# A change to a kernel

A Trainium2 kernel in Tile. Each change is traced through the code before it is run; then its result is given, and at the end why.

## The inputs

From the reference program:

~~~python
D_MODEL = 1024
BATCH = 1
SEQ = 1024
DEPTH = 1
D_MIX = D_MODEL
D_CONV = D_MIX // 2
CONV_GROUPS = 8
D_GLA = D_MIX - D_CONV
GLA_HEADS = 4
HEAD_V = D_GLA // GLA_HEADS
HEAD_K = HEAD_V // 2
D_GLA_K = GLA_HEADS * HEAD_K
GATE_RANK = 16
GATE_NORMALIZER = 16.0
CHUNK = 64
D_FF = 2816
CONV_WIDTH = 3
EPS = 1e-6
SPLIT_SIZES = (D_CONV, D_CONV, D_CONV,
               D_GLA_K, D_GLA_K, D_GLA, D_GLA,
               GATE_RANK, GATE_RANK)
D_IN = sum(SPLIT_SIZES)
kernel_name = "hybrid_shortconv_gla_convffn_encoder"
_drawn_inputs = setup_inputs
def setup_inputs(seed: int = 0) -> dict:
    key = jax.random.key(seed)
    ks = jax.random.split(key, 20)
    f32 = jnp.float32
    nrm = lambda k, shape, scale: jax.random.normal(k, shape, f32) * scale
    gain = lambda k, shape: 1.0 + 0.05 * jax.random.normal(k, shape, f32)
    return {
        "x": jax.random.normal(ks[0], (BATCH, SEQ, D_MODEL), f32),
        "norm_mix_pre": gain(ks[1], (DEPTH, D_MODEL)),
        "norm_mix_post": gain(ks[2], (DEPTH, D_MODEL)),
        "norm_ffn_pre": gain(ks[3], (DEPTH, D_MODEL)),
        "norm_ffn_post": gain(ks[4], (DEPTH, D_MODEL)),
        "w_in": nrm(ks[5], (DEPTH, D_MODEL, D_IN), D_MODEL ** -0.5),
        "conv_a": nrm(ks[6], (DEPTH, CONV_WIDTH, D_CONV), CONV_WIDTH ** -0.5),
        "gate_up_fwd": nrm(ks[7], (DEPTH, GATE_RANK, D_GLA_K), GATE_RANK ** -0.5),
        "gate_bias_fwd": nrm(ks[8], (DEPTH, D_GLA_K), 0.1),
        "gate_up_bwd": nrm(ks[9], (DEPTH, GATE_RANK, D_GLA_K), GATE_RANK ** -0.5),
        "gate_bias_bwd": nrm(ks[10], (DEPTH, D_GLA_K), 0.1),
        "gla_head_norm": gain(ks[11], (DEPTH, HEAD_V)),
        "w_out": nrm(ks[12], (DEPTH, D_MIX, D_MODEL), D_MIX ** -0.5),
        "w_up": nrm(ks[13], (DEPTH, D_MODEL, 2 * D_FF), D_MODEL ** -0.5),
        "conv_ffn": nrm(ks[14], (DEPTH, CONV_WIDTH, 2 * D_FF), CONV_WIDTH ** -0.5),
        "w_down": nrm(ks[15], (DEPTH, D_FF, D_MODEL), D_FF ** -0.5),
    }
def setup_inputs(seed=0):
    import zlib
    import numpy as np
    out = dict(_drawn_inputs(seed))
    spreads = {}
    factors = {'gate_bias_fwd': 4.621, 'gate_bias_bwd': 4.306}
    for name, (base, spread) in spreads.items():
        noise = np.random.default_rng([zlib.crc32(name.encode()), seed]).standard_normal(out[name].shape)
        drawn = base * np.exp(spread * noise) if base else spread * noise
        out[name] = jnp.asarray(drawn.astype(out[name].dtype))
    for name, factor in factors.items():
        out[name] = (out[name] * factor).astype(out[name].dtype)
    return out
~~~

## The kernel

This version passes the check below. Parts that the changes do not touch are left out, as marked.

~~~python
from contextlib import ExitStack
import concourse.bass as bass
import concourse.tile as tile
from concourse import mybir
from concourse.masks import make_identity
from concourse._compat import with_exitstack
F32 = mybir.dt.float32
F32R = mybir.dt.float32r
I32 = mybir.dt.int32
AF = mybir.ActivationFunctionType
ALU = mybir.AluOpType
PSUM = bass.MemoryType.PSUM
DRAM = bass.MemoryType.DRAM
P = 128
D = 1024
L = 1024
KT = D // P
NT = L // P
HALF = 512
HEADS = 4
DK = 64
DV = 128
CH = 64
NC = L // CH
RANK = 16
FF = 2816
NFC = FF // P
EPS = 1e-6
O_GB, O_GC, O_GV, O_Q, O_K, O_V, O_GO, O_LR = 0, 512, 1024, 1536, 1792, 2048, 2560, 3072
VR = 544
VH = VR // 2
NQ = NFC // 2
NG = -(-NFC // 4)
N_IDLE = 26
# ... lines 35 to 55 left out
):
# ... lines 57 to 63 left out
    edge = ctx.enter_context(tc.tile_pool(name="edge", bufs=1, side="right"))
    edge.tile([P, 56], F32, tag="fill", name="fill_r")
    cpool = ctx.enter_context(tc.tile_pool(name="cpool", bufs=1))
    actp = ctx.enter_context(tc.tile_pool(name="actp", bufs=4))
    ypool = ctx.enter_context(tc.tile_pool(name="ypool", bufs=8))
    wpool = ctx.enter_context(tc.tile_pool(name="wpool", bufs=6))
    rawp = ctx.enter_context(tc.tile_pool(name="rawp", bufs=3))
    psp = ctx.enter_context(tc.tile_pool(name="psp", bufs=4, space=PSUM))
    dramp = ctx.enter_context(tc.tile_pool(name="dramp", bufs=8, space=DRAM))
    def ps_tile(name):
        return psp.tile([P, 1024], F32, tag="ps", name=name)
    def act_tile(name):
        return actp.tile([P, KT, HALF], F32R, tag="act", name=name)
    wu_d = dramp.tile([P, 4, 4, HALF], F32, tag="wud", name="wud", bufs=1)
    wu_p = {c: dramp.tile([P, 4, 4, P], F32, tag="wup", name=f"wup{c}", bufs=2) for c in (4, 5)}
    wd_d = [dramp.tile([P, 4, HALF], F32, tag="wdd", name=f"wdd{q}", bufs=NQ) for q in range(NQ)]
    def row_tile(name):
        return ypool.tile([P, D], F32, tag="y", name=name)
    def up_begin(k, tile, after):
        t = [tile(f"wu{k}{x}").rearrange("p (a n) -> p a n", a=2) for x in "gv"]
        for c, w in zip((0, FF), t):
            if after is not None:
                nc.gpsimd.tensor_copy(w[:, 0, 0:1], after)
            load = nc.gpsimd.dma_start(out=w, in_=w_up[:, k::4, c : c + HALF])
        loads.append(load)
        return t
    def block_sums(ag, av):
        nc.gpsimd.tensor_add(av[:, 1], av[:, 0], av[:, 1])
        nc.gpsimd.tensor_sub(av[:, 0], ag[:, 0], av[:, 0])
        nc.gpsimd.tensor_sub(ag[:, 0], av[:, 1], ag[:, 0])
        nc.gpsimd.tensor_sub(ag[:, 1], ag[:, 1], ag[:, 0])
    def up_end(k, ag, av):
        block_sums(ag, av)
        nc.gpsimd.dma_start(out=wu_d[:, 1:3, k, :], in_=av)
        nc.gpsimd.dma_start(out=wu_d[:, 0:4:3, k, :], in_=ag)
    def pair_begin(c, tile, after):
        t = [tile(f"wp{c}{x}") for x in "gv"]
        for o, w in zip((c, NFC + c), t):
            if after is not None:
                nc.gpsimd.tensor_copy(w[:, 0:1], after)
            v = w.rearrange("p (k n) -> p k n", n=P)
            for ks in (slice(0, 4), slice(4, KT)):
                load = nc.gpsimd.dma_start(out=v[:, ks], in_=w_up[:, ks, o * P : (o + 1) * P])
        loads.append(load)
        return [w.rearrange("p (a n) -> p a n", a=2) for w in t]
    def pair_end(c, ag, av):
        block_sums(ag, av)
        nc.gpsimd.dma_start(out=wu_p[c][:, 1:3].rearrange("p a k n -> p a (k n)"), in_=av)
        nc.gpsimd.dma_start(out=wu_p[c][:, 0:4:3].rearrange("p a k n -> p a (k n)"), in_=ag)
    def down_begin(q, tile, after):
        w1, w2 = (tile(f"wd{2 * q + i}r") for i in range(2))
        for i, w in enumerate((w1, w2)):
            if after is not None:
                nc.gpsimd.tensor_copy(w[:, 0:1], after)
            load = nc.gpsimd.dma_start(out=w, in_=w_down[(2 * q + i) * P : (2 * q + i + 1) * P, :])
        loads.append(load)
        return w1, w2
    def down_end(q, w1, w2):
        lo, hi = slice(0, HALF), slice(HALF, D)
        nc.gpsimd.tensor_sub(w1[:, lo], w1[:, hi], w1[:, lo])
        nc.gpsimd.tensor_sub(w1[:, hi], w2[:, hi], w1[:, hi])
        nc.gpsimd.tensor_sub(w2[:, hi], w2[:, hi], w1[:, lo])
        nc.gpsimd.tensor_sub(w2[:, lo], w2[:, lo], w2[:, hi])
        for i, w in enumerate((w1, w2)):
            nc.gpsimd.dma_start(out=wd_d[q][:, 2 * i : 2 * i + 2, :].rearrange("p a t -> p (a t)"), in_=w)
    def border_tile(name):
        return wpool.tile([P, D], F32R, tag="w", name=name).bitcast(F32)
    def late_tile(name):
        return sp.tile([P, D], F32, tag="r", name=name)
# ... lines 133 to 135 left out
    def side(tile=row_tile, after=None, ahead=0):
        if jobs:
            begin, end, i = jobs.pop(0)
            begun.append((end, i, begin(i, tile, after)))
        while len(begun) > ahead:
            end, i, t = begun.pop(0)
            with tc.issue_after(loads[-1].ins) if ahead else ExitStack():
                end(i, *t)
    NPB = 21
    eps = cpool.tile([P, 1], F32, tag="eps", name="eps")
    prm = cpool.tile([P, P + NPB], F32, tag="prm", name="prm")
    ident = cpool.tile([P, P], F32, tag="ident", name="ident")
    make_identity(nc, ident)
    nc.vector.memset(eps, EPS)
    small = ctx.enter_context(tc.tile_pool(name="small", bufs=4))
    small.tile([P, 32], F32, tag="fill", name="fill_l", bufs=1)
    pinned = [False]
    def keep(ins):
        return tc.keep_in_program_order(ins) if pinned[0] else ins
    def rstd_of(ss, width, rest=None):
        n = ss.shape[1]
        v = small.tile([P, n], F32, tag=f"rv{n}", name="rv", bufs=4 if n == 1 else 2)
        a = small.tile([P, n], F32, tag=f"rs{n}", name="rs", bufs=4 if n == 1 else 2)
        t = small.tile([P, n], F32, tag=f"rt{n}", name="rt", bufs=4 if n == 1 else 2)
        bias = eps[:, 0:1] if rest is None else rest
        keep(nc.scalar.activation(a, ss, AF.Ln, bias=bias, scale=1.0 / width))
        keep(nc.vector.tensor_scalar(v, ss, 1.0 / width, bias, op0=ALU.mult, op1=ALU.add))
        keep(nc.scalar.activation(a, a, AF.Exp, scale=-0.5))
        if n == 1:
            keep(nc.vector.scalar_tensor_tensor(t, a, v[:, 0:1], a, op0=ALU.mult, op1=ALU.mult))
        else:
            nc.vector.tensor_mul(t, a, a)
            nc.vector.tensor_mul(t, t, v)
        keep(nc.vector.tensor_scalar(t, t, -0.5, 1.5, op0=ALU.mult, op1=ALU.add))
        keep(nc.vector.tensor_mul(a, a, t))
        return a
    def gain_tile(pool, g, name, bufs):
        t = pool.tile([P, D], F32, tag=name, name=name, bufs=bufs)
        nc.sync.dma_start(out=t, in_=g[0:1, :].broadcast_to([P, D]))
        return t
    def split_weight(raw, shape, name, pool=None, tag="w"):
        pool = pool or wpool
        hi = pool.tile(shape, F32R, tag=tag, name=name + "h")
        lo = pool.tile(shape, F32R, tag=tag, name=name + "l")
        nc.scalar.copy(hi, raw)
        nc.vector.tensor_sub(lo, raw, hi.bitcast(F32))
        return hi, lo
    def load_cols(pieces, name):
        n = sum(w for _, _, w in pieces)
        raw = rawp.tile([P, KT, n], F32, tag="raw", name=name + "r")
        o = 0
        for src, c0, w in pieces:
            nc.sync.dma_start(out=raw[:, :, o : o + w], in_=src[:, :, c0 : c0 + w])
            o += w
        return split_weight(raw, [P, KT, n], name)
    def act_table(name):
        tc.keep_in_program_order(nc.scalar.preload_act_table_set(name))
    def feature_chunk_halves(w, act, name, apart=False):
        wh, wl = w
        ps = ps_tile(name)
# ... lines 196 to 208 left out
    def feature_chunk(w, act, name):
        wh, wl = w
        ps = ps_tile(name)
        o = [ps[:, hf * HALF : (hf + 1) * HALF] for hf in range(2)]
        for k in range(KT):
            for a, wt in ((0, wh), (1, wh), (0, wl)):
                for hf in range(2):
                    nc.tensor.matmul(o[hf], wt[:, k, :], act[hf][a][:, k, :], start=(k == 0 and wt is wh and a == 0),
                                     stop=(k == KT - 1 and wt is wl))
            if between:
                between.pop(0)()
        return ps
# ... lines 221 to 238 left out
    def transpose_split(h, act, t, name, parts=1):
        for _ in transpose_steps(h, act, t, name, parts):
            pass
    hT = [(act_tile(f"hTh{i}"), act_tile(f"hTl{i}")) for i in range(2)]
    mix = ExitStack()
    gp = mix.enter_context(tc.tile_pool(name="gp", bufs=1))
    V = [gp.tile([P, HEADS * DV], F32, tag=f"V{t}", name=f"V{t}") for t in range(NT)]
    lrT = gp.tile([96, L], F32R, tag="lrT", name="lrT")
    up96 = gp.tile([96, HEADS, P], F32R, tag="up96", name="up96")
    gates = ExitStack()
    tp = gates.enter_context(tc.tile_pool(name="tp", bufs=1, side="right"))
    yT = [None] * KT
    def split(hi, lo, src):
        nc.scalar.copy(hi, src)
        nc.vector.tensor_sub(lo, src, hi.bitcast(F32))
    def product(o, a, b, start):
        (ah, al), (bh, bl) = a, b
        for k in range(4):
            for q, (w, m) in enumerate(((ah, bh), (ah, bl), (al, bh))):
                nc.tensor.matmul(o, w[:, k, :], m[:, k, :], start=start and k == 0 and q == 0, stop=k == 3 and q == 2,
                                 skip_group_check=True)
    def bank(name):
        return ps_tile(name)[:, 0:HALF]
    g_sums = [None] * 4
    g_last = [None] * 2
    def gate_sums(i, ps):
        sl = slice(i * P, (i + 1) * P)
        if i % 2 == 0:
            g_last[i // 2] = row_tile(f"gl{i}").rearrange("p (i k t) -> p i k t", i=2, t=P)
        last = g_last[i // 2][:, i % 2]
        g_sums[i] = row_tile(f"gs{i}").rearrange("p (k t) -> p k t", t=P)
        t3, t2 = g_sums[i][:, 0:4], g_sums[i][:, 4:8]
        nc.scalar.copy(last, ps[:, 4:8, :])
        nc.vector.tensor_sub(t3, last, ps[:, 0:4, :])
        nc.vector.tensor_add(t2, t3, hT[0][0][:, 0:4, sl].bitcast(F32))
        nc.vector.tensor_add(t2, t2, hT[0][1][:, 0:4, sl].bitcast(F32))
    def gate_sum_1(i):
        last = g_last[i // 2][:, i % 2]
        nc.vector.tensor_sub(last, last, g_sums[i][:, 4:8])
        return last
    def gate_sum_4(i):
        sl = slice(i * P, (i + 1) * P)
        t4 = g_sums[i][:, 4:8]
        nc.gpsimd.tensor_sub(t4, hT[0][0][:, 4:8, sl].bitcast(F32), t4)
        nc.gpsimd.tensor_add(t4, t4, hT[0][1][:, 4:8, sl].bitcast(F32))
        return t4
    def gate_block(pool, n, src):
        v = pool.tile([P, KT, HALF], F32R, tag="t", name=f"gt{n}").rearrange("p (a k) t -> p a k t", a=2)
        for i in range(4):
            sl = slice(i * P, (i + 1) * P)
            split(v[:, 0, :, sl], v[:, 1, :, sl], src(i))
        return v[:, 0], v[:, 1]
    def gate_load(c):
        raw = rawp.tile([P, KT, P], F32, tag="raw", name=f"go{c}r")
        nc.sync.dma_start(out=raw, in_=w_in[:, :, O_GO + c * P : O_GO + (c + 1) * P])
        return raw
    def gate_operand(raw, shape, name):
        h, l = (wpool.tile(shape, F32R, tag="w", name=f"{name}{x}") for x in "hl")
        split(h, l, raw)
        return h, l
    def gate_weights(p, rg):
        h, l = gate_operand(rg, [P, KT, P], f"go{p}")
        return (h[:, 0:4], l[:, 0:4]), (h[:, 4:8], l[:, 4:8])
    def gate_tiles(p, names):
        return [wpool.tile([P, KT, P], F32R, tag="w", name=f"gs{p}{x}") for x in names]
    def gate_sums_w(rg, rv, w):
        split(w[:, 0], w[:, 1], rv[:, 4:8])
        block_sums(*(r.rearrange("p (a k) n -> p a (k n)", a=2) for r in (rg, rv)))
        return {"a22": (w[:, 0], w[:, 1])}
    def gate_operands(s, rg, rv, tiles):
        for raw, (h, l), names in zip((rg, rv), tiles, (("s2", "s4"), ("s3", "s1"))):
            split(h, l, raw)
            for a, name in enumerate(names):
                s[name] = h[:, 4 * a : 4 * a + 4], l[:, 4 * a : 4 * a + 4]
    act_table("natural_log_exp_and_others")
    with ExitStack() as n1:
        np_ = n1.enter_context(tc.tile_pool(name="np", bufs=2))
        xts = [np_.tile([P, D], F32, tag="x", name=f"x{t}", bufs=4) for t in range(NT)]
        lr96 = np_.tile([P, NT, 96], F32R, tag="lr96", name="lr96", bufs=1)
        def load_x(t):
            nc.sync.dma_start(out=xts[t], in_=x[t * P : (t + 1) * P, :])
        def load_vr(i):
            pool = rawp if i < 3 else np_
            raw = pool.tile([P, 2, VR], F32, tag="raw", name=f"vr{i}r", bufs=3 if i < 3 else 1)
            nc.sync.dma_start(out=raw[:, :, 0:512], in_=w_in[:, 2 * i : 2 * i + 2, O_V : O_V + 512])
            nc.sync.dma_start(out=raw[:, :, 512:VR], in_=w_in[:, 2 * i : 2 * i + 2, O_LR : O_LR + 32])
            return raw
# ... lines 326 to 332 left out
        stk = np_.tile([P, 2, P], F32, tag="stk", name="stk", bufs=1)
# ... lines 334 to 341 left out
        def vr_tiles(i):
            pool = wpool if i < 3 else np_
            return [pool.tile([P, 2, VR], F32R, tag="w", name=f"vr{i}{c}") for c in "hl"]
        vrw = [vr_tiles(i) for i in range(4)]
        def split_hi(i):
            keep(nc.scalar.copy(vrw[i][0], vraw[i]))
        def split_lo(i):
            keep(nc.vector.tensor_sub(vrw[i][1], vraw[i], vrw[i][0].bitcast(F32)))
        def norm_stats(t):
            hs[t] = h = np_.tile([P, D], F32, tag="h", name=f"h{t}")
            ss = small.tile([P, 1], F32, tag="ss", name=f"ss{t}")
            keep(nc.scalar.activation(h, xts[t], AF.Square, accum_out=ss))
            return rstd_of(ss, D)
        def norm_scale(t, rs, parts=1):
            for i in range(parts):
                r = slice(i * D // parts, (i + 1) * D // parts)
                keep(nc.vector.scalar_tensor_tensor(hs[t][:, r], xts[t][:, r], rs[:, 0:1], g1[:, r],
                                                    op0=ALU.mult, op1=ALU.mult))
# ... lines 360 to 378 left out
        def take(it, n):
            for _ in range(n):
                next(it, None)
        pinned[0] = True
        idle = ps_tile("idle")[:, 0:P]
        for _ in range(N_IDLE):
            keep(nc.tensor.transpose(idle, ident, ident))
        rs = norm_stats(0)
        norm_scale(0, rs, 2)
        split_hi(0)
        split_lo(0)
# ... lines 390 to 407 left out
        order = [(k, i) for i in (0, 2, 1) for k in range(KT)]
        for t in range(1, NT):
            pv = proj_v(t, order)
            if t == 1:
                take(pv, 12)
            if t + 2 < NT:
                norm_scale(t + 2, norm_stats(t + 2))
            if t + 1 < NT:
                transpose_split(hs[t + 1], hT, t + 1, f"tx{t + 1}")
            if t + 3 < NT:
                load_x(t + 3)
            take(pv, 25)
            if t == 2:
                pinned[0] = False
            if t == 2:
                side(after=hs[t][:, 0:1])
# ... lines 424 to 428 left out
        t4 = [gate_sum_4(i) for i in range(4)]
        early = ps_tile("pga")
        pa = [early[:, p * HALF : (p + 1) * HALF] for p in range(2)]
        b1 = tuple(x[:, 0:4] for x in hT[0]), tuple(x[:, 4:8] for x in hT[0])
        cv = [row_tile(f"yT{5 + 2 * p}") for p in range(2)]
        for p in range(2):
            product(pa[p], a[p][0], b1[0], True)
        for p in range(2):
            copied = nc.scalar.copy(cv[p][:, 0:HALF], pa[p])
        pp = ps_tile("pprm")
        nc.tensor.transpose(pp[:, 0:P], stk[:, 0, :], ident)
        nc.tensor.transpose(pp[:, P : P + NPB], stk[0:NPB, 1, :], ident[0:NPB, 0:NPB])
        prm_in = nc.vector.tensor_copy(prm, pp[:, 0 : P + NPB])
        pt = ps_tile("plr")
        for t in range(NT):
            nc.tensor.transpose(pt[0:96, t * P : (t + 1) * P], lr96[:, t, :].bitcast(F32), ident)
        nc.vector.tensor_copy(lrT, pt[0:96, :])
        up_raw = np_.tile([32, HEADS, P], F32, tag="upraw", name="upraw", bufs=1)
        nc.gpsimd.memset(up_raw, 0.0)
        nc.sync.dma_start(out=up_raw[0:RANK, :, 0:DK], in_=gate_up_fwd[0].rearrange("r (h d) -> r h d", d=DK))
        nc.sync.dma_start(out=up_raw[RANK : 2 * RANK, :, DK:P], in_=gate_up_bwd[0].rearrange("r (h d) -> r h d", d=DK))
        with tc.issue_after(prm_in.ins):
            nc.vector.tensor_copy(up96[0:32], up_raw)
            nc.vector.tensor_copy(up96[32:64], up_raw)
            nc.vector.tensor_sub(up96[64:96], up_raw, up96[0:32].bitcast(F32))
    tp2 = gates.enter_context(tc.tile_pool(name="tp2", bufs=3, side="right"))
    for p in range(2):
        product(pa[p], a[p][1], b1[1], False)
    with tc.issue_after(copied.ins):
        qk0 = load_cols([(w_in, O_Q, DK), (w_in, O_K, DK)], "qk0")
    ps_qk0 = feature_chunk(qk0, hT, "pqk0")
    w = rawp.tile([P, 2, 4, P], F32R, tag="raw", name="gv0")
# ... lines 461 to 463 left out
    gT[1] = gate_block(tp2, 1, lambda i: t1[i])
    lo, hi = slice(0, HALF), slice(HALF, L)
    cg = [row_tile(f"yT{4 + 2 * p}") for p in range(2)]
    for p in range(2):
        nc.scalar.copy(cg[p][:, lo], pa[p])
    gT[3] = gate_block(tp2, 3, lambda i: g_sums[i][:, 0:4])
    gT[4] = gate_block(tp2, 4, lambda i: t4[i])
    gT[5] = tuple(x[:, 4:8] for x in hT[1])
    for p in range(2):
        w = gs[p]
        pb, pc = bank(f"pgb{p}"), bank(f"pgc{p}")
        product(pb, w["s2"], gT[2], True)
        nc.vector.tensor_add(cg[p][:, hi], cv[p][:, lo], pb)
        product(pc, w["s1"], gT[1], True)
        added = nc.vector.tensor_add(cv[p][:, hi], cv[p][:, lo], pc)
        if p == 0:
            rg, rv = gate_load(2), gate_load(3)
            w1 = wpool.tile([P, 2, 4, P], F32R, tag="w", name="gv1")
            with tc.issue_after(added.ins):
                gs.append(gate_sums_w(rg, rv, w1))
        product(pb, w["s3"], gT[3], False)
        added = nc.vector.tensor_add(cv[p][:, hi], cv[p][:, hi], pb)
        if p == 0:
            tiles = gate_tiles(1, ("2h", "2l")), gate_tiles(1, ("3h", "3l"))
            with tc.issue_after(added.ins):
                gate_operands(gs[1], rg, rv, tiles)
        product(pc, w["s4"], gT[5], False)
        nc.vector.tensor_add(cg[p][:, hi], cg[p][:, hi], pc)
        product(pb, w["a22"], gT[4], False)
        nc.vector.tensor_add(cv[p][:, lo], cv[p][:, lo], pb)
        yT[4 + 2 * p], yT[5 + 2 * p] = cg[p], cv[p]
    gates.close()
    gp = mix.enter_context(tc.tile_pool(name="gp2", bufs=1))
    def ffn_tap(t, r):
        return prm[:, t * 44 + r : t * 44 + r + 1]
    def conv_tap(t, r):
        return prm[:, 132 + t * 4 + r : 132 + t * 4 + r + 1]
    g_head = prm[:, 144:145]
    def gate_bias(h):
        return prm[:, 145 + h : 146 + h]
    mask = gp.tile([P, 2, CH], I32, tag="mask", name="mask")
    rst = gp.tile([P, NC, CH], F32, tag="rst", name="rst")
    rstv = rst.rearrange("p c i -> p (c i)")
    Am = gp.tile([P, 2, HALF], F32, tag="Am", name="Am")
    nc.gpsimd.memset(rst, 1.0)
    nc.gpsimd.memset(rst[0:DK, :, 0:1], 0.0)
    nc.gpsimd.memset(rst[DK:P, :, CH - 1 : CH], 0.0)
    mtmp = Am.rearrange("p a i -> p (a i)")[:, 0 : 2 * CH].rearrange("p (a i) -> p a i", a=2)
    nc.gpsimd.memset(mtmp, 1.0)
    for hf in range(2):
        r = slice(hf * CH, (hf + 1) * CH)
        nc.gpsimd.affine_select(out=mtmp[r, 0, :], in_=mtmp[r, 0, :], pattern=[[1, CH]], base=0,
                                channel_multiplier=-1, compare_op=ALU.is_ge, fill=0.0)
        nc.gpsimd.affine_select(out=mtmp[r, 1, :], in_=mtmp[r, 1, :], pattern=[[-1, CH]], base=0,
                                channel_multiplier=1, compare_op=ALU.is_ge, fill=0.0)
    nc.vector.tensor_copy(mask, mtmp)
    nc.gpsimd.memset(Am, 0.0)
    units = ExitStack()
    mp = units.enter_context(tc.tile_pool(name="mp", bufs=1, side="right"))
    def unit(tag, name, dt=F32, bufs=1):
        return mp.tile([P, L], dt, tag=tag, name=name, bufs=bufs)
    S = mp.tile([P, NC, DV], F32, tag="S", name="S")
    nc.vector.memset(S[0:DK, 0, :], 0.0)
    nc.vector.memset(S[DK:P, NC - 1, :], 0.0)
    last_act = [None]
    left = []
    copied, gated = {}, [None]
    def gla_head(h):
        if h:
            w = load_cols([(w_in, O_Q + h * DK, DK), (w_in, O_K + h * DK, DK)], f"qk{h}")
            ps = feature_chunk(w, hT, f"pqk{h}")
        else:
            ps = ps_qk0
        qd = unit("qd", f"qd{h}", bufs=2)
        kd = unit("kd", f"kd{h}")
        nc.scalar.activation(qd[0:DK], ps[0:DK], AF.Copy, scale=DK ** -0.5)
        nc.scalar.activation(qd[DK:P], ps[0:DK], AF.Copy, scale=DK ** -0.5)
        nc.vector.tensor_copy(kd[0:DK], ps[DK:P])
        nc.scalar.copy(kd[DK:P], ps[DK:P])
        yield
        pg = ps_tile(f"pg{h}")
        for hf in range(2):
            nc.tensor.matmul(pg[:, hf * HALF : (hf + 1) * HALF], up96[:, h, :], lrT[:, hf * HALF : (hf + 1) * HALF],
                             start=True, stop=True)
        m = unit("m", f"m{h}")
        cum = unit("cum", f"cum{h}")
        with tc.issue_after(gated[0].ins) if h == 1 else ExitStack():
            nc.scalar.activation(cum, pg, AF.Abs, bias=gate_bias(h))
        nc.vector.tensor_scalar(m, pg, gate_bias(h), 0.0, op0=ALU.add, op1=ALU.min)
        nc.scalar.activation(cum, cum, AF.Exp, scale=-1.0)
        nc.scalar.activation(cum, cum, AF.Ln, bias=1.0)
        nc.vector.tensor_sub(m, m, cum)
        nc.vector.tensor_tensor_scan(cum[0:DK], rstv[0:DK], m[0:DK], 0.0, op0=ALU.mult, op1=ALU.add)
        nc.vector.tensor_tensor_scan(cum[DK:P, ::-1], rstv[DK:P, ::-1], m[DK:P, ::-1], 0.0, op0=ALU.mult, op1=ALU.add)
        cl = small.tile([P, NC], F32, tag="cl", name=f"cl{h}", bufs=2)
        dec = small.tile([P, NC], F32, tag="dec", name=f"dec{h}", bufs=2)
        cumv = cum.rearrange("p (c i) -> p c i", i=CH)
        nc.vector.tensor_copy(cl[0:DK], cumv[0:DK, :, CH - 1])
        nc.vector.tensor_copy(cl[DK:P], cumv[DK:P, :, 0])
        s = 1.0 / 16.0
        nc.scalar.activation(dec, cl, AF.Exp, scale=s)
        kin = unit("kin", f"kin{h}")
        nc.scalar.activation(m, cum, AF.Exp, scale=s)
        nc.scalar.activation(kin, cum, AF.Exp, scale=-s)
        nc.vector.tensor_sub(cumv, cl.unsqueeze(2).to_broadcast([P, NC, CH]), cumv)
        nc.scalar.activation(cum, cum, AF.Exp, scale=s)
        nc.vector.tensor_mul(qd, qd, m)
        nc.vector.tensor_mul(kin, kin, kd)
        nc.vector.tensor_mul(cum, cum, kd)
        yield
        A = gp.tile([P, HALF], F32, tag="A", name=f"A{h}")
        tiles = {}
        def decayed():
            pk = ps_tile(f"pko{h}")
            for t in range(NT):
                nc.tensor.transpose(pk[:, t * P : (t + 1) * P], cum[:, t * P : (t + 1) * P], ident)
            tiles["koT"] = unit("koT", f"koT{h}")
            copied[h] = nc.scalar.copy(tiles["koT"], pk)
        def scores(i):
            if i == 0:
                tiles["sc"] = ps_tile(f"sc{h}")
            sc = tiles["sc"]
            for c in range(4 * i, 4 * i + 4):
                r = slice((c % 2) * CH, (c % 2 + 1) * CH)
                tk = slice(c * CH, (c + 1) * CH)
                for d in range(2):
                    dr = slice(d * DK, (d + 1) * DK)
                    o0 = d * HALF + (c // 2) * CH
                    nc.tensor.matmul(sc[r, o0 : o0 + CH], kin[dr, tk], qd[dr, tk], start=True, stop=True)
            if i == 3:
                for d in range(2):
                    nc.vector.copy_predicated(
                        Am[:, d, :].rearrange("p (c i) -> p c i", i=CH),
                        mask[:, d : d + 1, :].to_broadcast([P, NC // 2, CH]),
                        sc[:, d * HALF : (d + 1) * HALF].rearrange("p (c i) -> p c i", i=CH))
                nc.vector.tensor_add(A, Am[:, 0, :], Am[:, 1, :])
        def states(i):
            b = i // 2
            if i % 2 == 0:
                tiles["kv"] = ps_tile(f"kv{h}_{b}")
            kv = tiles["kv"]
            for c8 in range(4 * (i % 2), 4 * (i % 2) + 4):
                t = b * 4 + c8 // 2
                par = c8 % 2
                r = slice(par * CH, (par + 1) * CH)
                o0 = par * HALF + (c8 // 2) * DV
                nc.tensor.matmul(kv[:, o0 : o0 + DV], tiles["koT"][r, t * P : (t + 1) * P], V[t][r, h * DV : (h + 1) * DV],
                                 start=True, stop=True)
            if i % 2 == 0:
                return
            kvv = kv.rearrange("p (a i d) -> p a i d", a=2, d=DV)
            for par in range(2):
                lo_c = b * 8 + par
                n = 4 if lo_c + 6 + 1 <= NC - 1 else 3
                nc.scalar.copy(S[0:DK, lo_c + 1 : lo_c + 1 + 2 * n - 1 : 2, :], kvv[0:DK, par, 0:n, :])
                i0 = 1 if lo_c == 0 else 0
                c0 = lo_c + 2 * i0
                n = 4 - i0
                last_act[0] = nc.scalar.copy(S[DK:P, c0 - 1 : c0 - 1 + 2 * n - 1 : 2, :], kvv[DK:P, par, i0:4, :])
            if b == 1:
                scan()
        def step_f(c):
            nc.vector.scalar_tensor_tensor(S[0:DK, c + 1, :], S[0:DK, c, :], dec[0:DK, c : c + 1], S[0:DK, c + 1, :],
                                           op0=ALU.mult, op1=ALU.add)
        def step_b(c):
            nc.vector.scalar_tensor_tensor(S[DK:P, c - 1, :], S[DK:P, c, :], dec[DK:P, c : c + 1], S[DK:P, c - 1, :],
                                           op0=ALU.mult, op1=ALU.add)
        def scan():
            for c in range(1, 8):
                step_f(c)
            for i in range(8, 15):
                step_b(NC + 6 - i)
                step_f(i)
            for c in range(7, 0, -1):
                step_b(c)
        def all_states():
            for step in left:
                step()
            left.clear()
            for i in range(4):
                states(i)
        between.extend((decayed, lambda: None, all_states, lambda: None, lambda: [scores(i) for i in range(4)]))
        yield
        po = ps_tile(f"po{h}")
        for inner in (True, False):
            for c in range(NC) if inner else (c for g in range(0, NC, 4) for c in (g, g + 2, g + 1, g + 3)):
                t, par = divmod(c, 2)
                o0 = par * HALF + t // 2 * DV
                o = po[t % 2 * CH : (t % 2 + 1) * CH, o0 : o0 + DV]
                if inner:
                    r = slice(par * CH, (par + 1) * CH)
                    nc.tensor.matmul(o, A[r, t * CH : (t + 1) * CH], V[t][r, h * DV : (h + 1) * DV],
                                     start=t < 2, stop=False, skip_group_check=True)
                else:
                    nc.tensor.matmul(o, qd[:, c * CH : (c + 1) * CH], S[:, c, :], start=False, stop=True,
                                     skip_group_check=True)
        on = unit("sq", f"on{h}")
        ov = on.rearrange("p (t d) -> p t d", d=DV)
        ss = small.tile([P, NT], F32, tag="ssh", name=f"ssh{h}", bufs=2)
        with tc.high_priority() if h == 0 else ExitStack():
            nc.scalar.activation(on, po, AF.Square)
            nc.vector.reduce_sum(out=ss, in_=ov, axis=mybir.AxisListType.X)
            rs = rstd_of(ss, DV)
            nc.vector.tensor_mul(ov, po.rearrange("p (t d) -> p t d", d=DV), rs.unsqueeze(2).to_broadcast([P, NT, DV]))
        yield
        def outputs():
            pt = ps_tile(f"pot{h}")
            ptv = pt.rearrange("p (a b c i) -> p a b c i", b=2, c=2, i=CH)
            for s in range(NT):
                nc.tensor.transpose(ptv[:, s % 4, :, s // 4, :], on[:, s * P : (s + 1) * P], ident)
            nc.vector.scalar_tensor_tensor(yT[4 + h], pt, g_head, yT[4 + h], op0=ALU.mult, op1=ALU.mult)
        if h + 1 < HEADS:
            left.append(outputs)
        else:
            outputs()
    def conv_tile(j, last):
        w = load_cols([(w_in, O_GC + j * P, P)], f"gc{j}")
        ps = feature_chunk(w, hT, f"pgc{j}")
        c = unit("cc", f"c{j}")
        nc.scalar.copy(c, ps)
        yield
        w = load_cols([(w_in, O_GV + j * P, P)], f"gv{j}")
        ps = feature_chunk(w, hT, f"pgv{j}")
        nc.vector.tensor_mul(c, c, ps)
        u = unit("cu", f"u{j}")
        nc.scalar.activation(u, c, AF.Copy, scale=conv_tap(1, j))
        nc.vector.scalar_tensor_tensor(u[:, 1:L], c[:, 0 : L - 1], conv_tap(0, j), u[:, 1:L], op0=ALU.mult, op1=ALU.add)
        nc.vector.scalar_tensor_tensor(u[:, 0 : L - 1], c[:, 1:L], conv_tap(2, j), u[:, 0 : L - 1],
                                       op0=ALU.mult, op1=ALU.add)
        yield
        w = load_cols([(w_in, O_GB + j * P, P)], f"gb{j}")
        yT[j] = ypool.tile([P, L], F32, tag="y", name=f"yT{j}")
        if last:
            pinned[0] = True
            for i, ps in enumerate(feature_chunk_halves(w, hT, f"pgb{j}", True)):
                if i % 2:
                    r = slice(i // 2 * HALF, (i // 2 + 1) * HALF)
                    nc.vector.tensor_mul(yT[j][:, r], u[:, r], ps[:, r])
            pinned[0] = False
        else:
            nc.vector.tensor_mul(yT[j], u, feature_chunk(w, hT, f"pgb{j}"))
    def conv_steps():
        for j in range(4):
            yield from conv_tile(j, j == 3)
            yield
# ... lines 709 to 711 left out
        side(after=cg[1][:, HALF : HALF + 1], ahead=1)
# ... lines 713 to 740 left out
    w2p = ffn.enter_context(tc.tile_pool(name="w2p", bufs=4))
    def act2_tile(name, shape=(P, KT, HALF)):
        return act2.tile(list(shape), F32R, tag="act2", name=name)
    cvp = ffn.enter_context(tc.tile_pool(name="cvp", bufs=3))
    korder = [4, 5, 6, 7, 0, 1, 2, 3]
    def piece(tag, name):
        if tag in ("w", "r"):
            return (w2p if tag == "w" else cvp).tile([P, D], F32R, tag=tag, name=name)
        return unit(tag, name, F32R, 2 if tag == "qd" else 1)
    homes = [("qd", "kd"), ("m", "cum"), ("kin", "koT"), ("qd", "r"), ("r", "r"), ("S",), ("w", "sq"), ("cc", "cu")]
    wo = {}
    for k, home in zip(korder, homes):
        raw = rawp.tile([P, D], F32, tag="raw", name=f"wo{k}r")
        nc.sync.dma_start(out=raw, in_=w_out[k * P : (k + 1) * P, :])
        if len(home) == 1:
            both = mp.tile([P, 2, D], F32R, tag=home[0], name=f"wo{k}")
            wo[k] = both[:, 0, :], both[:, 1, :]
        else:
            wo[k] = tuple(piece(tag, f"wo{k}{c}") for tag, c in zip(home, "hl"))
        with tc.issue_after(last_act[0].ins):
            split(*wo[k], raw)
    yS = [(act_tile(f"yh{i}"), act_tile(f"yl{i}")) for i in range(2)]
    def split_y(hf):
        for k in korder:
            split(yS[hf][0][:, k, :], yS[hf][1][:, k, :], yT[k][:, hf * HALF : (hf + 1) * HALF])
    x2d = [dramp.tile([P, D], F32, tag="x2d", name=f"x2d{t}") for t in range(NT)]
    ep = ExitStack()
    op = ep.enter_context(tc.tile_pool(name="op", bufs=1))
    gpost = gain_tile(op, norm_mix_post, "gpost", 1)
    g2 = gain_tile(op, norm_ffn_pre, "g2", 1)
    hn = [None] * NT
    normed = [None] * NT
    def behind(t):
        stack = ExitStack()
        for ins in normed[t]:
            stack.enter_context(tc.issue_after(ins.ins))
        return stack
    def w_out_tile(t):
        x2 = row_tile(f"x2_{t}")
        nc.sync.dma_start(out=x2, in_=x[t * P : (t + 1) * P, :])
        ps = ps_tile(f"pw{t}")
        yh, yl = yS[t // 4]
        sl = slice((t % 4) * P, (t % 4 + 1) * P)
        for i, k in enumerate(korder):
            wh, wl = wo[k]
            for q, (a, w) in enumerate(((yh, wh), (yh, wl), (yl, wh))):
                for n in range(2):
                    ins = nc.tensor.matmul(ps[:, n * HALF : (n + 1) * HALF], a[:, k, sl], w[:, n * HALF : (n + 1) * HALF],
                                           start=(i == 0 and q == 0), stop=(i == KT - 1 and q == 2))
                    if t == 0:
# ... lines 791 to 793 left out
        ss = small.tile([P, 1], F32, tag="ss", name=f"ssy{t}")
        nc.scalar.activation(tmp, ps, AF.Square, accum_out=ss)
        rs = rstd_of(ss, D)
        nc.vector.scalar_tensor_tensor(tmp, ps, rs[:, 0:1], gpost, op0=ALU.mult, op1=ALU.mult)
        nc.vector.tensor_add(x2, tmp, x2)
        nc.sync.dma_start(out=x2d[t], in_=x2)
        ss = small.tile([P, 1], F32, tag="ss", name=f"ssx{t}")
        normed_a = nc.scalar.activation(tmp, x2, AF.Square, accum_out=ss)
        rs = rstd_of(ss, D)
        normed[t] = normed_a, nc.vector.scalar_tensor_tensor(tmp, x2, rs[:, 0:1], g2, op0=ALU.mult, op1=ALU.mult)
    b1 = []
    sums = [None] * 4
    b22 = [None] * 2
    def h2_transpose(t):
        ps = ps_tile(f"tx2_{t}").rearrange("p (k t) -> p k t", t=P)
        for k in range(KT):
            nc.tensor.transpose(ps[:, k, :], hn[t][:, k * P : (k + 1) * P], ident)
        i = t % 4
        sl = slice(i * P, (i + 1) * P)
        if t == 0:
            b1.extend((act_tile("b1h"), act_tile("b1l")))
# ... lines 815 to 820 left out
        sums[i] = row_tile(f"sums{i}").rearrange("p (k t) -> p k t", t=P)
# ... lines 822 to 840 left out
    def w_tile(name, shape):
        n_w[0] += 1
        pool = wpool if n_w[0] % 10 < 6 else w2p
        return pool.tile(shape, F32R, tag="w", name=name)
    def spare_tile(name):
        return w_tile(name, [P, D]).bitcast(F32)
    n_raw = [0]
    N_R = 2
    def raw_tile(shape, name, ring=2):
        n_raw[0] += 1
        if ring == 2 and n_raw[0] % 6 >= 3:
            return cvp.tile(shape, F32, tag="r", name=name)
        return rawp.tile(shape, F32, tag="raw", name=name)
    def load(shape, src, name, ring=2):
        raw = raw_tile(shape, name, ring)
        nc.sync.dma_start(out=raw, in_=src)
        return raw
    def load_gate(c, ring=2):
        return load([P, KT, P], w_up[:, :, c * P : (c + 1) * P], f"ug{c}r", ring)
    def split_gate(c, rg):
        h, l = (w_tile(f"ug{c}{x}", [P, KT, P]) for x in "hl")
        split(h, l, rg)
        return (h[:, 0:4], l[:, 0:4]), (h[:, 4:8], l[:, 4:8])
    def split_sums(c, z, name):
        h, l = (w_tile(f"us{c}{name}{x}", [P, 2, 4, P]) for x in "hl")
        split(h, l, z)
        return (h[:, 0], l[:, 0]), (h[:, 1], l[:, 1])
    def split_last(c, rv):
        w = w_tile(f"uv{c}", [P, 2, 4, P])
        split(w[:, 0], w[:, 1], rv)
        return w[:, 0], w[:, 1]
    pair = {}
    N_EARLY, N_DRAM = 4, 6
    def begin_sums(c, ring=2):
        t = pair.setdefault(c, {})
        g = wu_d[:, :, :, c * P : (c + 1) * P] if c < N_EARLY else wu_p[c]
        t["r23"], t["r14"] = (raw_tile([P, 2, 4, P], f"us{c}{i}r", ring) for i in range(2))
        for i, z in enumerate((t["r23"], t["r14"])):
            for a in range(2):
                nc.sync.dma_start(out=z[:, a], in_=g[:, 2 * i + a])
        r = (NFC + c) * P
        t["rv"] = load([P, 4, P], w_up[:, 4:8, r : r + P], f"uv{c}r", ring)
    def sum_tile(c, i, shape, name):
        if c % 2 == 0:
            pool, tag = ((sp, "r"), (sp, "r"), (cvp, "r"), (cvp, "r"))[i]
        else:
            pool, tag = ((rawp, "raw"), (rawp, "raw"), (rawp, "raw"), (cvp, "r"))[i]
        return pool.tile(shape, F32, tag=tag, name=name)
    def make_sums(c):
        t = pair.setdefault(c, {})
        t["rg"], rv = (sum_tile(c, i, [P, KT, P], f"u{x}{c}r") for i, x in enumerate("gv"))
        for w, o in ((t["rg"], c), (rv, NFC + c)):
            nc.sync.dma_start(out=w, in_=w_up[:, :, o * P : (o + 1) * P])
        t["r23"], t["r14"] = (sum_tile(c, 2 + i, [P, 2, 4, P], f"us{c}{i}r") for i in range(2))
        t["rv"] = rv[:, 4:8]
        s2, s3, s1, s4 = t["r23"][:, 0], t["r23"][:, 1], t["r14"][:, 0], t["r14"][:, 1]
        nc.gpsimd.tensor_add(s1, rv[:, 0:4], rv[:, 4:8])
        nc.gpsimd.tensor_sub(s2, s1, t["rg"][:, 0:4])
        nc.gpsimd.tensor_sub(s3, t["rg"][:, 0:4], rv[:, 0:4])
        nc.gpsimd.tensor_sub(s4, t["rg"][:, 4:8], s2)
    def begin(c, t=None):
        pair[c] = {}
        raw = load_gate(c, 0)
        with ExitStack() if t is None else behind(t):
            pair[c]["a11"], pair[c]["a12"] = split_gate(c, raw)
    def first(c, pa=None, cv=None):
        s = pair[c]
        s["pa"] = bank(f"pa{c}") if pa is None else pa
        s["cv"] = row_tile(f"cv{c}") if cv is None else cv
        product(s["pa"], s["a11"], (b1[0][:, 0:4], b1[1][:, 0:4]), True)
    def first_out(c):
        nc.scalar.copy(pair[c]["cv"][:, 0:HALF], pair[c]["pa"])
    def second(c):
        s = pair[c]
        product(s["pa"], s["a12"], (b1[0][:, 4:8], b1[1][:, 4:8]), False)
    def early_cv(c):
        return cvp.tile([P, D], F32, tag="r", name=f"cv{c}")
# ... lines 918 to 929 left out
    act2 = ffn.enter_context(tc.tile_pool(name="act2", bufs=3, side="right"))
    sp = ffn.enter_context(tc.tile_pool(name="sp", bufs=N_R))
    h2_transpose(5)
    early = [ps_tile(f"pa{i}") for i in range(2)]
    def early_bank(c):
        return early[c // 2][:, c % 2 * HALF : (c % 2 + 1) * HALF]
# ... lines 936 to 950 left out
    T = {}
    def block_tile(n, name):
        T[n] = act_tile(name) if n in (1, 2) else act2_tile(name)
        v = T[n].rearrange("p (a k) t -> p a k t", a=2)
        T[n] = (v[:, 0], v[:, 1])
        return T[n]
    def split_block(n, src):
        h, l = block_tile(n, f"t{n}")
        for i in range(4):
            sl = slice(i * P, (i + 1) * P)
            split(h[:, :, sl], l[:, :, sl], src(i))
    def last_block(i):
        return b22[i // 2][:, i % 2]
    def sum_1(i):
        t1, t2 = sums[i][:, 0:4], sums[i][:, 4:8]
        nc.vector.tensor_sub(t1, last_block(i), t2)
        return t1
    def sum_4(i):
        sl = slice(i * P, (i + 1) * P)
        t4 = sums[i][:, 4:8]
        nc.vector.tensor_sub(t4, b1[0][:, 4:8, sl].bitcast(F32), t4)
        nc.vector.tensor_add(t4, t4, b1[1][:, 4:8, sl].bitcast(F32))
        return t4
# ... lines 974 to 979 left out
    act_d = [dramp.tile([P, 7, HALF], F32, tag="actd", name=f"actd{q}", bufs=NQ) for q in range(NQ)]
    odd = {}
    def dwconv(r, src, name):
        u = row_tile(name)
        nc.scalar.activation(u, src, AF.Copy, scale=ffn_tap(1, r))
        nc.vector.scalar_tensor_tensor(u[:, 1:L], src[:, 0 : L - 1], ffn_tap(0, r), u[:, 1:L], op0=ALU.mult, op1=ALU.add)
        nc.vector.scalar_tensor_tensor(u[:, 0 : L - 1], src[:, 1:L], ffn_tap(2, r), u[:, 0 : L - 1],
                                       op0=ALU.mult, op1=ALU.add)
        return u
    def up(c, before=iter(())):
# ... lines 990 to 994 left out
        if N_EARLY <= c + 2 < N_DRAM:
            g = (sp, cvp)[c % 2].tile([P, KT, P], F32, tag="r", name=f"ug{c + 2}r")
# ... lines 997 to 1055 left out
        last_act[0] = nc.scalar.activation(ug, ug, AF.Silu)
# ... lines 1057 to 1082 left out
    gpost2 = rawp.tile([P, D], F32, tag="raw", name="gpost2")
# ... lines 1084 to 1112 left out
    open_tile = [None]
    def passes(o, h, l, t, start, stop, r=slice(0, HALF)):
        sl = slice(t * P, (t + 1) * P)
        for i, (a, b) in enumerate(((h, h), (h, l), (l, h))):
            nc.tensor.matmul(o, a[:, 0, sl], b[:, 1, r], start=start and i == 0, stop=stop and i == 2,
                             skip_group_check=True)
    def big_product(m, banks, start):
        for q in range(NQ):
            h, l = operands(m, q)
            for t in range(4):
                passes(banks[t], h, l, t, start and q == 0, q == NQ - 1)
    def four_banks(name):
        tiles = [ps_tile(f"{name}{i}") for i in range(2)]
        return [tiles[t % 2][:, t // 2 * HALF : (t // 2 + 1) * HALF] for t in range(4)]
    lo, hi = slice(0, HALF), slice(HALF, D)
    y = [row_tile(f"y{t}") for t in range(NT)]
    def evict(rows, half, bank, add=None):
        for t in range(4):
            o = y[rows + t][:, half]
            if add is None:
                nc.scalar.copy(o, bank[t])
            else:
                done = nc.vector.tensor_add(o, y[add[0] + t][:, add[1]], bank[t])
        return done if add else None
# ... lines 1137 to 1158 left out
    def out_tile(t):
        x2 = raw_tile([P, D], f"x2r{t}")
        (nc.gpsimd if t < 4 else nc.sync).dma_start(out=x2, in_=x2d[t])
        o = w_tile(f"o{t}", [P, D]).bitcast(F32)
        yg = w_tile(f"yg{t}", [P, D]).bitcast(F32)
        ss = small.tile([P, 3], F32, tag="ssf", name=f"ssf{t}")
        return x2, o, yg, ss
    def finish(t, x2, yg, o, rs):
        if t == NT - 2:
            nc.scalar.activation(o, yg, AF.Copy, scale=rs[:, 0:1])
            nc.gpsimd.tensor_add(o, o, x2)
            nc.gpsimd.dma_start(out=out[t * P : (t + 1) * P, :], in_=o)
            return
        for r in (lo, hi) if t == NT - 1 else (slice(0, D),):
            nc.vector.scalar_tensor_tensor(o[:, r], yg[:, r], rs[:, 0:1], x2[:, r], op0=ALU.mult, op1=ALU.add)
            (nc.gpsimd if t < 4 else nc.sync).dma_start(out=out[t * P : (t + 1) * P, r], in_=o[:, r])
    for t in range(4):
        x2, o, yg, ss = out_tile(t)
# ... lines 1177 to 1182 left out
        x2, o, yg, ss = out_tile(r4)
# ... lines 1184 to 1207 left out
_INS = ['x', 'norm_mix_pre', 'norm_mix_post', 'norm_ffn_pre', 'norm_ffn_post', 'w_in', 'conv_a',
        'gate_up_fwd', 'gate_bias_fwd', 'gate_up_bwd', 'gate_bias_bwd', 'gla_head_norm',
        'w_out', 'w_up', 'conv_ffn', 'w_down']
_OUTS = [((1, 1024, 1024), 'float32')]
def kernel(**inputs):
# ... lines 1213 to 1219 left out
    for name in _INS:
        a = _np.ascontiguousarray(inputs[name])
        arrays[f"in_{name}_dram"] = a
        args.append(nc.dram_tensor(f"in_{name}_dram", a.shape, _mybir.dt.from_np(a.dtype), kind="ExternalInput").ap())
    for i, (shape, dtype) in enumerate(_OUTS):
        dt = _mybir.dt.from_np(_np.dtype(dtype))
        args.append(nc.dram_tensor(f"out_{i}_dram", shape, dt, kind="ExternalOutput").ap())
# ... lines 1227 to 1232 left out
~~~

## The check

Each version is built for the chip and then run in the instruction-level simulator with its race detector on. The run must end, and the outputs must be finite and agree with the reference within bounds. A version can fail by a data race, a semaphore race, a deadlock, NaN or inf, wrong values, a read of memory that it has not written, or a refusal by the build. The simulator fills memory that was never written with NaN and refuses most reads of bytes that still belong to an earlier tile. Tile gives a tile its slot at its first write; tiles of one tag take their slots in the order in which the code first writes them, while other ready work may be reordered; a deadlock over slots is found when the kernel is built. The race detector takes semaphore waits and drains, with what follows from them, as order. Queue order serves between TensorE's matmuls and transposes, except in the row-tile case below; on another engine it does not order a compute instruction's write after an earlier compute instruction's read, whatever the distance. It also counts as data races, when nothing orders them, two engines on one PSUM bank and 32-partition quadrant, reads included; two matmuls from different row tiles of one tiling mode into one bank and quadrant; and two Pool instructions in which different Q7 cores both read or both write the same 16 partitions, the cores being counted from each operand's start partition. A wait on an engine's compute instruction covers its earlier compute instructions. Most reads of SBUF or PSUM bytes last written under another tensor's name are refused, padding included.

## Change 1, to the kernel above

~~~diff
--- before.py
+++ after.py
@@ -523,9 +523,8 @@
     def unit(tag, name, dt=F32, bufs=1):
         return mp.tile([P, L], dt, tag=tag, name=name, bufs=bufs)
     S = mp.tile([P, NC, DV], F32, tag="S", name="S")
-    nc.vector.memset(S[0:DK, 0, :], 0.0)
-    nc.vector.memset(S[DK:P, NC - 1, :], 0.0)
-    last_act = [None]
+    nc.vector.memset(S[:, 0, :], 0.0)
+    last_act, stepped = [None], [None]
     left = []
     copied, gated = {}, [None]
     def gla_head(h):
@@ -561,7 +560,8 @@
         nc.vector.tensor_copy(cl[0:DK], cumv[0:DK, :, CH - 1])
         nc.vector.tensor_copy(cl[DK:P], cumv[DK:P, :, 0])
         s = 1.0 / 16.0
-        nc.scalar.activation(dec, cl, AF.Exp, scale=s)
+        nc.scalar.activation(dec[0:DK], cl[0:DK], AF.Exp, scale=s)
+        nc.scalar.activation(dec[DK:P], cl[DK:P, ::-1], AF.Exp, scale=s)
         kin = unit("kin", f"kin{h}")
         nc.scalar.activation(m, cum, AF.Exp, scale=s)
         nc.scalar.activation(kin, cum, AF.Exp, scale=-s)
@@ -617,25 +617,14 @@
                 n = 4 if lo_c + 6 + 1 <= NC - 1 else 3
                 nc.scalar.copy(S[0:DK, lo_c + 1 : lo_c + 1 + 2 * n - 1 : 2, :], kvv[0:DK, par, 0:n, :])
                 i0 = 1 if lo_c == 0 else 0
-                c0 = lo_c + 2 * i0
+                c1 = NC - lo_c - 6
                 n = 4 - i0
-                last_act[0] = nc.scalar.copy(S[DK:P, c0 - 1 : c0 - 1 + 2 * n - 1 : 2, :], kvv[DK:P, par, i0:4, :])
+                last_act[0] = nc.scalar.copy(S[DK:P, c1 : c1 + 2 * n - 1 : 2, :],
+                                             kvv[DK:P, par, i0:4, :][:, ::-1, :])
             if b == 1:
-                scan()
-        def step_f(c):
-            nc.vector.scalar_tensor_tensor(S[0:DK, c + 1, :], S[0:DK, c, :], dec[0:DK, c : c + 1], S[0:DK, c + 1, :],
-                                           op0=ALU.mult, op1=ALU.add)
-        def step_b(c):
-            nc.vector.scalar_tensor_tensor(S[DK:P, c - 1, :], S[DK:P, c, :], dec[DK:P, c : c + 1], S[DK:P, c - 1, :],
-                                           op0=ALU.mult, op1=ALU.add)
-        def scan():
-            for c in range(1, 8):
-                step_f(c)
-            for i in range(8, 15):
-                step_b(NC + 6 - i)
-                step_f(i)
-            for c in range(7, 0, -1):
-                step_b(c)
+                for c in range(1, NC - 1):
+                    stepped[0] = nc.vector.scalar_tensor_tensor(S[:, c + 1, :], S[:, c, :], dec[:, c : c + 1],
+                                                                S[:, c + 1, :], op0=ALU.mult, op1=ALU.add)
         def all_states():
             for step in left:
                 step()
@@ -644,27 +633,34 @@
                 states(i)
         between.extend((decayed, lambda: None, all_states, lambda: None, lambda: [scores(i) for i in range(4)]))
         yield
-        po = ps_tile(f"po{h}")
-        for inner in (True, False):
-            for c in range(NC) if inner else (c for g in range(0, NC, 4) for c in (g, g + 2, g + 1, g + 3)):
+        po = [ps_tile(f"po{h}{x}") for x in "fb"]
+        def out_of(c, d):
+            t, par = divmod(c, 2)
+            o0 = par * HALF + t // 2 * DV
+            return po[d][t % 2 * CH : (t % 2 + 1) * CH, o0 : o0 + DV]
+        seen = set()
+        for turn in range(3):
+            for c in range(NC):
                 t, par = divmod(c, 2)
-                o0 = par * HALF + t // 2 * DV
-                o = po[t % 2 * CH : (t % 2 + 1) * CH, o0 : o0 + DV]
-                if inner:
-                    r = slice(par * CH, (par + 1) * CH)
-                    nc.tensor.matmul(o, A[r, t * CH : (t + 1) * CH], V[t][r, h * DV : (h + 1) * DV],
-                                     start=t < 2, stop=False, skip_group_check=True)
+                d = par ^ (turn == 2)
+                r = slice(d * DK, (d + 1) * DK)
+                bank = (d, par, t % 2)
+                if turn == 0:
+                    w, v = A[r, t * CH : (t + 1) * CH], V[t][r, h * DV : (h + 1) * DV]
                 else:
-                    nc.tensor.matmul(o, qd[:, c * CH : (c + 1) * CH], S[:, c, :], start=False, stop=True,
-                                     skip_group_check=True)
+                    w, v = qd[r, c * CH : (c + 1) * CH], S[r, NC - 1 - c if d else c, :]
+                nc.tensor.matmul(out_of(c, d), w, v, start=bank not in seen, stop=turn > 0, skip_group_check=True)
+                seen.add(bank)
         on = unit("sq", f"on{h}")
         ov = on.rearrange("p (t d) -> p t d", d=DV)
         ss = small.tile([P, NT], F32, tag="ssh", name=f"ssh{h}", bufs=2)
         with tc.high_priority() if h == 0 else ExitStack():
-            nc.scalar.activation(on, po, AF.Square)
-            nc.vector.reduce_sum(out=ss, in_=ov, axis=mybir.AxisListType.X)
+            nc.scalar.copy(on, po[1])
+            nc.vector.tensor_add(on, on, po[0])
+            nc.scalar.activation(po[0], on, AF.Square)
+            nc.vector.reduce_sum(out=ss, in_=po[0].rearrange("p (t d) -> p t d", d=DV), axis=mybir.AxisListType.X)
             rs = rstd_of(ss, DV)
-            nc.vector.tensor_mul(ov, po.rearrange("p (t d) -> p t d", d=DV), rs.unsqueeze(2).to_broadcast([P, NT, DV]))
+            nc.vector.tensor_mul(ov, ov, rs.unsqueeze(2).to_broadcast([P, NT, DV]))
         yield
         def outputs():
             pt = ps_tile(f"pot{h}")
~~~

### Trace

1. The diff, hunk by hunk.
- Hunk 1: the two half memsets of `S` become one, `S[:, 0, :]`. `stepped` is added.
- Hunk 2: `dec` is written in two activations; the lower half reads `cl[DK:P, ::-1]`.
- Hunk 3: the backward copies from `kvv` go to `S[DK:P, c1::2]` in reversed order. `scan` becomes one loop over all 128 partitions.
- Hunk 4: `po` becomes two tiles of tag "ps" (4 slots of 2 banks). Three turns of K=64 matmuls; `start` comes from `seen`. `on` takes the sum, the squares go into `po[0]`.

2. Layout of the backward state. Old: `S[DK:P, c]` is the state for chunk c, zero at 15, with S[c-1] = dec[c]·S[c] + kv[c]. Write S'[j] = S[15-j]. Then S'[0] = 0, and kv[c] belongs at j = 15-(c-1) = 16-c. The memset `S[:, 0, :]` zeroes slot 0 on both halves. Does anything overwrite slot 0? Forward copies start at `lo_c + 1` ≥ 1; the backward ones are counted next.

3. Backward copies. `kvv[:, par, i]` holds chunk 8b + 2i + par.
- b=0, par=0: `i0` = 1, n = 3, `c1` = 10. Slots 10, 12, 14 take i = 3, 2, 1, chunks 6, 4, 2. 16-c gives 10, 12, 14.
- b=0, par=1: `c1` = 9, n = 4. Slots 9, 11, 13, 15 take chunks 7, 5, 3, 1.
- b=1, par=0: `c1` = 2. Slots 2, 4, 6, 8 take chunks 14, 12, 10, 8.
- b=1, par=1: `c1` = 1. Slots 1, 3, 5, 7 take chunks 15, 13, 11, 9.
Slots 1 to 15 are each written once per head, slot 0 never, and the highest slice end is 9+7 = 16. Forward copies cover 1,3,5,7; 2,4,6,8; 9,11,13,15; 10,12,14. All of `S` is written before it is read.

4. The scan. S'[j+1] = S[14-j] = dec[15-j]·S'[j] + kv[15-j]. The loop multiplies by `dec[:, c]`, whose lower half is exp(cl[15-c]/16) after the reversal. Trip c=1: slot 2 = dec[14]·kv[15] + kv[14]. Trip c=14: slot 15 = dec[1]·slot 14 + kv[1], the state for chunk 0. The forward half runs c = 1..14 as before. All four operands start at partition 0, so no two SBUF inputs start in different quadrants. `cl` stays unreversed for `tensor_sub(cumv, cl..., cumv)`; that line needs chunk order and has it. The chain of in-place steps is tracked as accesses to tile `S`, so Tile puts the waits that the removed steps had.

5. Reversed operands on ScalarE. `cl[DK:P, ::-1]` has an innermost step of -1 in SBUF; the PSUM read has a middle step of -128 elements starting at i=3 and ending at `i0`, inside the bank of `par`. Both steps lie along the partition, fit 16 bits and are element aligned. The Trainium skill, "SBUF — State Buffer", says later dims are copied as written step and count pairs; its backward measurement is on VectorE only. For ScalarE the Trainium skill does not say. No printed line refuses it; a small risk of refusal remains.

6. Row tiles and banks. Every matmul now has K=64 with `r` set by d: d=0 reads partitions 0-63, d=1 reads 64-127. The output goes to `po[d]`. So `po[0]` takes only the upper row tile and `po[1]` only the lower, and live tiles share no bank. Both operands start at the same partition: in turn 0 d = par, the old `A[r]`, `V[t][r]`; in turns 1 and 2 `qd[r]`, `S[r]`. Operator check: `par ^ (turn == 2)` is par in turns 0 and 1, 1-par in turn 2. Could a reused slot meet a matmul of another row tile from an earlier tile? Each earlier "ps" tile is read by ScalarE or VectorE after its matmuls, and the release waits on those readers, which closes that.

7. Written-bits. The Trainium skill, "PSUM — Partial Sum Buffer", says `start` clears the bits of the whole bank on the quadrants written, and a matmul without it overwrites where the bit is clear. The key (d, par, t%2) names tile, bank and the 64-partition half (two quadrants).
- Turn 0: keys (0,0,0) at c=0, (1,1,0) at c=1, (0,0,1) at c=2, (1,1,1) at c=3 start. c=4 (t=2, columns 128-255) finds clear bits and overwrites; c=15 writes `po[1]` partitions 64-127, columns 896-1023.
- Turn 1: same keys, no start, each block adds onto turn 0.
- Turn 2: keys (1,0,·) and (0,1,·) are new banks; c=0..3 start, the rest overwrite.
No start lands on a bank and half holding a partial sum. Each tile gets 2 banks × 2 halves × 4 blocks, all written.

8. Values. Even chunk c: `po[0]` holds A·V + q_f·S_f[c], `po[1]` holds q_b·`S[64:128, 15-c]` = q_b·S_b[c]. Odd chunk: `po[1]` holds A·V + q_b·S_b, `po[0]` holds q_f·S_f. Both tiles use the same `o0` and partitions, so their sum equals the old K=128 result up to fp32 rounding.

9. Epilogue. `nc.scalar.copy(on, po[1])` writes all of `on` before `tensor_add(on, on, po[0])`, which has one PSUM input. `activation(po[0], on, AF.Square)` is an fp32 ScalarE write to PSUM; it reads `on` from the add, so it waits on the VectorE read of `po[0]`. `reduce_sum` waits on the Square. `on` keeps the unsquared sum for `tensor_mul(ov, ov, rs)`, in place at identical addresses. No two engines meet on a bank unordered.

10. Slots of "ps". One more tile is taken per head. `po[1]` is freed by the copy, `po[0]` by `reduce_sum`; neither needs a later "ps" tile. First writes come in order, `po[0]` at c=0, `po[1]` at c=1. What is live then? `pko`, both `kv` and `sc` are released by readers written earlier. The conv chunk that runs `between` is released by its copy or multiply. The driver of the generators is left out, so whether that reader is written before `po` is not printed. If it holds one slot, the two `po` tiles still fit in four. `on` needs slot "sq" of the previous head, freed by `outputs`, which `all_states` runs earlier along with its `pot` tile. No cycle shows.

11. `stepped` is set and, in the printed lines, unused; `scan`, `step_f` and `step_b` have no other printed caller. `both` of tag "S" still waits for the release of `S`. SBUF use is unchanged.

12. Weighing. The index mapping, flags and coverage all close, and no fault is certain. What remains possible: a refusal of the reversed ScalarE operands, then a slot cycle in unprinted driver lines. The riskiest new access is the K=64 accumulation from two row tiles; `po[d]` in `out_of` and `start=bank not in seen` close it. The version is expected to pass.

Verdict before the run: it passes the check (chance of passing: 80 in 100).

### Result

The version passed the check.

## Why change 1 passed

A near version failed with a data race:

~~~text
PsumBankConflict: PSUM bank conflict (core 0): PE WRITE(po0_1696) and the earlier PE WRITE(po0_1696) both use PSUM bank 6, partitions 0-31, and nothing orders them: the earlier instruction is PE instruction #981 and engine PE is only synchronized with PE instructions through #884. PSUM collision: two Tensor Engine matmuls from different row tiles (stationary operands at SBUF partitions 0 and 64, tiling mode 64x64) write the same PSUM bank quadrant (partitions 0-63 and 0-63) without ordering. The PE array runs different row tiles of one tiling mode concurrently; on trn2 this is NRT error 1004 (PSUM_COLLISION) at 4 or more fp32 columns per matmul and silently wrong sums at 1-2 columns.
[cut]
~~~

From that version to this one:

~~~diff
--- before.py
+++ after.py
@@ -634,28 +634,32 @@
         between.extend((decayed, lambda: None, all_states, lambda: None, lambda: [scores(i) for i in range(4)]))
         yield
-        po = ps_tile(f"po{h}")
-        def out_of(c):
+        po = [ps_tile(f"po{h}{x}") for x in "fb"]
+        def out_of(c, d):
             t, par = divmod(c, 2)
             o0 = par * HALF + t // 2 * DV
-            return po[t % 2 * CH : (t % 2 + 1) * CH, o0 : o0 + DV]
-        for c in range(NC):
-            t, par = divmod(c, 2)
-            r = slice(par * CH, (par + 1) * CH)
-            nc.tensor.matmul(out_of(c), A[r, t * CH : (t + 1) * CH], V[t][r, h * DV : (h + 1) * DV],
-                             start=t < 2, stop=False, skip_group_check=True)
-        for turn in range(2):
+            return po[d][t % 2 * CH : (t % 2 + 1) * CH, o0 : o0 + DV]
+        seen = set()
+        for turn in range(3):
             for c in range(NC):
-                d = c % 2 ^ turn
+                t, par = divmod(c, 2)
+                d = par ^ (turn == 2)
                 r = slice(d * DK, (d + 1) * DK)
-                nc.tensor.matmul(out_of(c), qd[r, c * CH : (c + 1) * CH], S[r, NC - 1 - c if d else c, :],
-                                 start=False, stop=turn == 1, skip_group_check=True)
+                bank = (d, par, t % 2)
+                if turn == 0:
+                    w, v = A[r, t * CH : (t + 1) * CH], V[t][r, h * DV : (h + 1) * DV]
+                else:
+                    w, v = qd[r, c * CH : (c + 1) * CH], S[r, NC - 1 - c if d else c, :]
+                nc.tensor.matmul(out_of(c, d), w, v, start=bank not in seen, stop=turn > 0, skip_group_check=True)
+                seen.add(bank)
         on = unit("sq", f"on{h}")
         ov = on.rearrange("p (t d) -> p t d", d=DV)
         ss = small.tile([P, NT], F32, tag="ssh", name=f"ssh{h}", bufs=2)
         with tc.high_priority() if h == 0 else ExitStack():
-            nc.scalar.activation(on, po, AF.Square)
-            nc.vector.reduce_sum(out=ss, in_=ov, axis=mybir.AxisListType.X)
+            nc.scalar.copy(on, po[1])
+            nc.vector.tensor_add(on, on, po[0])
+            nc.scalar.activation(po[0], on, AF.Square)
+            nc.vector.reduce_sum(out=ss, in_=po[0].rearrange("p (t d) -> p t d", d=DV), axis=mybir.AxisListType.X)
             rs = rstd_of(ss, DV)
-            nc.vector.tensor_mul(ov, po.rearrange("p (t d) -> p t d", d=DV), rs.unsqueeze(2).to_broadcast([P, NT, DV]))
+            nc.vector.tensor_mul(ov, ov, rs.unsqueeze(2).to_broadcast([P, NT, DV]))
         yield
         def outputs():
~~~

The change splits the state matmul, K=128 in the kernel before the change, into two K=64 halves, `qd[r]` with `S[r]`, so each chunk's output needs both row tiles (partitions 0 and 64). The Trainium skill, "PSUM — Partial Sum Buffer", says matmuls from different row tiles of one tiling mode must not write one bank and quadrant unsynchronised; the message states the same rule.

The near version kept one `po`. There `out_of(c)` picks the bank by `par`, while `d = c % 2 ^ turn` flips the row tile at `turn` 1. The pair is likely chunk 0 of that turn (stationary `qd` at partition 64, output partitions 0-63) and an earlier even chunk with its stationary at partition 0. That fits "stationary operands at SBUF partitions 0 and 64" in `po0_1696`. The kernel before the change was safe because its K=64 matmuls used row tile `par` into bank `par`, and the K=128 ones are another tiling mode.

`return po[d][...]` keeps this version right: each tile takes one row tile only, and the halves are summed by `tensor_add(on, on, po[0])`. `start=bank not in seen` gives one start per tile, bank and 64-partition half, eight in all, so no partial sum has its written-bits cleared. The chip was not run.

The trace in hindsight. Step 6 decided it, tying the row tile to `po[d]`; step 7 closed the `start` flags. The counts of steps 3, 4 and 7 recompute correctly.

Step 6 says "Each earlier "ps" tile is read by ScalarE or VectorE"; `idle` has no printed reader. Its writes are full 128-partition transposes, so the verdict stands.

Step 10 rested on left-out driver lines, and "The conv chunk that runs `between`" was a guess; step 11 covered printed callers only.

The result settles both doubts of step 12: the build accepts the reversed ScalarE operands and finds no slot cycle over "ps". Reversed ScalarE reads on the chip: not run.

To carry over. When a K=128 matmul is split into K=64 halves, list for each PSUM bank and quadrant which start partitions its stationary operands use, and check that no two row tiles write it unordered. Then check that no `start` lands on a bank and quadrant group holding a partial sum; here `start` is set once per group, on the first write there.
